# A change to a kernel

A Trainium2 kernel in raw Bass. Each change is traced through the code before it is run; then its result is given, and at the end why.

## The inputs

From the reference program:

~~~python
D_MODEL = 1024
BATCH = 1
SEQ = 256
DEPTH = 1
DEC_BATCH = 8
DEC_SEQ = 1
PAST_LEN = 2048
PAGE_SIZE = 128
CONV_DIM = D_MODEL
CONV_W = 3
HEAD_DIM = 64
N_HEADS = D_MODEL // HEAD_DIM
N_KV = max(N_HEADS // 8, 1)
GROUP = N_HEADS // N_KV
WINDOW = 128
ATTN_BLOCK = 128
ATTN_SCALE = HEAD_DIM ** -0.5
N_BUCKETS = 32
MAX_DISTANCE = 128
NEG_INF = -1e30
N_EXPERTS = 32
TOP_K = 4
D_EXPERT = D_MODEL
SWIGLU_ALPHA = 1.702
SWIGLU_LIMIT = 7.0
MOE_BLOCK = 128
EPS = 1e-5
IN_SPLITS = (CONV_DIM, CONV_DIM, CONV_DIM, N_HEADS * HEAD_DIM, N_KV * HEAD_DIM, N_KV * HEAD_DIM, D_MODEL, D_MODEL)
IN_DIM = sum(IN_SPLITS)
kernel_name = 'hybrid_shortconv_swa_moe_step'
_drawn_inputs = setup_inputs
def setup_inputs(seed: int = 0) -> dict:
    key = jax.random.key(seed)
    ks = jax.random.split(key, 24)
    def nrm(k, shape, s):
        return jax.random.normal(k, shape, jnp.float32) * s
    win_buf = min(WINDOW, PAST_LEN)
    return {
        'x_prompt': nrm(ks[0], (BATCH, SEQ, D_MODEL), 1.0),
        'x_sample': nrm(ks[1], (DEC_BATCH, DEC_SEQ, D_MODEL), 1.0),
        'state_conv': nrm(ks[2], (DEPTH, DEC_BATCH, CONV_W - 1, CONV_DIM), 1.0),
        'cache_k_win': nrm(ks[3], (DEPTH, DEC_BATCH, win_buf, N_KV, HEAD_DIM), 1.0),
        'cache_v_win': nrm(ks[4], (DEPTH, DEC_BATCH, win_buf, N_KV, HEAD_DIM), 1.0),
        'rel_bias': nrm(ks[5], (N_BUCKETS, N_HEADS), 0.5),
        'attn_norm_w': 1.0 + nrm(ks[6], (DEPTH, D_MODEL), 0.01),
        'w_in': nrm(ks[7], (DEPTH, D_MODEL, IN_DIM), D_MODEL ** -0.5),
        'conv_w': nrm(ks[8], (DEPTH, CONV_W, CONV_DIM), CONV_W ** -0.5),
        'q_norm_w': 1.0 + nrm(ks[9], (DEPTH, HEAD_DIM), 0.01),
        'k_norm_w': 1.0 + nrm(ks[10], (DEPTH, HEAD_DIM), 0.01),
        'sinks': nrm(ks[11], (DEPTH, N_HEADS), 0.5),
        'w_out': nrm(ks[12], (DEPTH, D_MODEL, D_MODEL), D_MODEL ** -0.5),
        'ffn_norm_w': 1.0 + nrm(ks[13], (DEPTH, D_MODEL), 0.01),
        'w_router': nrm(ks[14], (DEPTH, D_MODEL, N_EXPERTS), D_MODEL ** -0.5),
        'b_router': nrm(ks[15], (DEPTH, N_EXPERTS), 0.01),
        'w_up': nrm(ks[16], (DEPTH, N_EXPERTS, D_MODEL, 2 * D_EXPERT), D_MODEL ** -0.5),
        'b_up': nrm(ks[17], (DEPTH, N_EXPERTS, 2 * D_EXPERT), 0.01),
        'w_down': nrm(ks[18], (DEPTH, N_EXPERTS, D_EXPERT, D_MODEL), D_EXPERT ** -0.5),
        'b_down': nrm(ks[19], (DEPTH, N_EXPERTS, D_MODEL), 0.01),
    }
def setup_inputs(seed=0):
    import zlib
    import numpy as np
    out = dict(_drawn_inputs(seed))
    spreads = {}
    factors = {'q_norm_w': 8.0,
     'k_norm_w': 4.485,
     'sinks': 41.36,
     'b_up': 8.0,
     'b_down': 8.0,
     'b_router': 2.928}
    for name, (base, spread) in spreads.items():
        noise = np.random.default_rng([zlib.crc32(name.encode()), seed]).standard_normal(out[name].shape)
        drawn = base * np.exp(spread * noise) if base else spread * noise
        out[name] = __import__('jax').numpy.asarray(drawn.astype(out[name].dtype))
    for name, factor in factors.items():
        out[name] = (out[name] * factor).astype(out[name].dtype)
    return out
~~~

## The kernel

This version passes the check below. Parts that the changes do not touch are left out, as marked.

~~~python
from contextlib import ExitStack
import numpy as np
import concourse.bass as bass
from concourse import mybir
from concourse.alu_op_type import AluOpType as ALU
F32 = mybir.dt.float32
BF16 = mybir.dt.bfloat16
I32 = mybir.dt.int32
ACT = mybir.ActivationFunctionType
AX = mybir.AxisListType
D = 1024
SEQ, DEC = 256, 8
NT = SEQ + DEC
KT = D // 128
HD, NKV, GROUP = 64, 2, 8
NH = NKV * GROUP
WIN = 128
NBUCKET, MAXDIST = 32, 128
NE, TOPK = 32, 4
FF = 1024
EPS = 1e-5
NEG = -1e30
ALPHA, LIMIT = 1.702, 7.0
TOK = [(0, 128), (128, 128), (256, DEC)]
CAP = 64
# ... lines 26 to 28 left out
SLOT = 4096
# ... lines 30 to 51 left out
C_ID, C_BLK, C_TRI, C_ONE, C_IOTA, C_BUCKET, C_SEL, C_HEAD, C_N = 0, 128, 256, 384, 512, 577, 705, 739, 867
# ... lines 53 to 75 left out
    for c, (kind, half) in enumerate(groups):
# ... lines 77 to 82 left out
def plan():
    after = {n: [] for n in range(len(TILES))}
# ... lines 85 to 94 left out
    after[9].append(("cache_cols", 1))
    for u in range(len(UNITS)):
# ... lines 97 to 110 stand in the diff
    return steps
STEPS = plan()
COLS_FIRST = next(a for what, a in STEPS if what == "h_cols")
# ... lines 114 to 125 stand in the diff
PAIR_FILLS = 10
REGATHER = 4
OUTPUTS = [(0, 0), (1, 0), (0, 1), (1, 1)]
BY_ACT = ("cg", "gc", "ga")
# ... lines 130 to 136 stand in the diff
    def next(self):
        self.n = self.n + 1
        return self.n
def build(nc, x_prompt, x_sample, state_conv, cache_k, cache_v, rel_bias, attn_norm_w, w_in, conv_w, q_norm_w,
          k_norm_w, sinks, w_out, ffn_norm_w, w_router, b_router, w_up, b_up, w_down, b_down, consts,
          y_prompt, y_sample, conv_prompt, k_prompt, v_prompt, conv_sample, k_sample, v_sample):
    with ExitStack() as ctx:
        def sb(name, shape, dt=F32):
            return ctx.enter_context(nc.sbuf_tensor(name, shape, dt))
        def sem(name):
            return ctx.enter_context(nc.semaphore(name))
        ring = sb("ring", [128, SLOTS, SLOT])
        x = sb("x", [128, 3, D])
        hn = sb("hn", [128, 3, D])
        cst = sb("cst", [128, C_N])
        rows = sb("rows", [128, 128])
        cols = sb("cols", [128, V_N])
        rb = sb("rb", [NBUCKET, NH])
# ... lines 155 to 168 left out
        stat = sb("stat", [128, 64])
# ... lines 170 to 180 left out
        hT = one.take(KT * NT).rearrange("p (k n) -> p k n", k=KT)
# ... lines 182 to 186 left out
        qT = one.take(KT * NT).rearrange("p (k n) -> p k n", k=KT)
# ... lines 188 to 191 left out
        k_cache = ya.rearrange("p k n -> p (k n)")[:, 0:1024].rearrange("p (b f) -> p b f", b=DEC)
        v_cache = hn_flat[:, 1024:2048].rearrange("p (b f) -> p b f", b=DEC)
        k_cacheT = hn_flat[:, 2048:3072].rearrange("p (b s) -> p b s", b=DEC)
# ... lines 195 to 197 left out
        sprobT = sb("sprobT", [128, 128])
        xrow = conv_row
        xsT = hn[:, 2, :].rearrange("p (k s) -> p k s", k=KT)
# ... lines 201 to 218 left out
        sel = two.take(64).bitcast(BF16).rearrange("p (e s) -> p e s", e=2)
        NPOS = PASSES * NE + 2
        pick = late[:, 0:384].rearrange("p (m e s) -> p m e s", m=3, e=2)
# ... lines 222 to 224 left out
        s_parts = tmp[:].rearrange("p a n -> p (a n)")[:, 0:D // 2].bitcast(BF16)
# ... lines 226 to 228 left out
        s_pick = stab[:, 0:CAP].bitcast(BF16).rearrange("p (e s) -> p e s", e=2)
        lg = sb("lg", [128, 3, NE])
        mask = sb("mask", [128, 3, NE], BF16)
        count_w = sb("count_w", [128, 2, 128], BF16)
# ... lines 233 to 237 left out
        zeros = table.rearrange("p h s -> p (h s)")[:, 0:256].bitcast(BF16)
# ... lines 239 to 241 left out
        pA = ctx.enter_context(nc.psum_tensor("pA", [128, 2048], F32))
        pB = ctx.enter_context(nc.psum_tensor("pB", [128, 2, 512], F32))
        pM = ctx.enter_context(nc.psum_tensor("pM", [128, 2, 512], F32))
        rev_dram = nc.dram_tensor("rev_scratch", (NH, 3 * WIN), F32, kind="Internal")
# ... lines 246 to 251 stand in the diff
        ring_free = sem("ring_free")
        last_full = sem("last_full")
# ... lines 254 to 257 left out
        misc_full = sem("misc_full")
        misc_free = sem("misc_free")
# ... lines 260 to 264 left out
        norm_sq = sem("norm_sq")
        norm_in = sem("norm_in")
        norm_rt = sem("norm_rt")
# ... lines 268 to 273 stand in the diff
        sink_col_loaded = sem("sink_col_loaded")
        sq_ready = sem("sq_ready")
# ... lines 276 to 279 left out
        k_cache_loaded = sem("k_cache_loaded")
# ... lines 281 to 305 left out
        pick_ready = sem("pick_ready")
        s_pick_ready = sem("s_pick_ready")
# ... lines 308 to 313 stand in the diff
        gpick_ready = sem("gpick_ready")
        sel_ready = sem("sel_ready")
# ... lines 316 to 323 left out
        y_ready_dve = sem("y_ready_dve")
# ... lines 325 to 330 stand in the diff
            if c == 0:
# ... lines 332 to 342 left out
        def _(sp):
            sp.dma_start(x[:, 0, :], x_prompt[0, 0:128, :]).then_inc(x_loaded[0], 16)
            sp.dma_start(x[0:DEC, 2, :], x_sample.rearrange("b t d -> (b t) d")).then_inc(x_loaded[2], 16)
# ... lines 346 to 352 stand in the diff
                if c < W_IN_CHUNKS:
# ... lines 354 to 359 left out
                for dst, src in parts:
                    sp.dma_start(dst, src).then_inc(ring_full[c % SLOTS], 16)
# ... lines 362 to 369 left out
            def pair(pairs2, odd, i, last=False):
                for j in range(PAIR_CHUNKS):
# ... lines 372 to 374 left out
                    if last and j == PAIR_CHUNKS - 1:
                        half = SLOT // 2
# ... lines 377 to 404 left out
            def store(fills):
# ... lines 406 to 410 left out
                sp.dma_start(y_sample.rearrange("b t d -> (b t) d"), xs_row).then_inc(final_stored, 16)
            store(PRE_FILLS + PAIR_FILLS * (PAIRS - 1) + 1)
            sp.wait_ge(flag_ready, 1)
            over = sp.value_load(flag[0:1, 0:1], min_val=0, max_val=1)
            sp.wait_ge(final_stored, 80)
            with sp.If(over > 0):
# ... lines 417 to 420 left out
                store(PRE_FILLS + PAIR_FILLS * PAIRS * PASSES - 5)
                sp.wait_ge(final_stored, 160)
        @block.gpsimd
# ... lines 424 to 432 stand in the diff
                           ffn_norm_w.rearrange("(j p r) -> p j r", p=128, r=UP_ROWS)).then_inc(fnorm_loaded, 16)
            pool.wait_ge(rev_stored, 16)
            def load_table(t0):
                for kv in range(NKV):
                    h0 = kv * GROUP + t0
                    src = bass.AP(rev_dram, h0 * 3 * WIN, [[1, 128], [3 * WIN, 4], [1, 2 * WIN]])
                    pool.dma_start(table[:, 4 * kv:4 * kv + 4, :], src).then_inc(table_loaded, 16)
            load_table(0)
            pool.wait_ge(misc_free, FILL["h_cols", 0])
            pool.dma_start(v_cache, cache_v.rearrange("b s h d -> s b (h d)")).then_inc(v_cache_loaded, 16)
            pool.dma_start(conv_sample[0, :, 0, :], state_conv[:, 1, :]).then_inc(stored, 16)
            pool.dma_start(k_sample[0, :, 0:WIN - 1].rearrange("b s h d -> b (s h d)"),
                           cache_k[:, 1:WIN].rearrange("b s h d -> b (s h d)")).then_inc(stored, 16)
# ... lines 446 to 452 left out
            pool.wait_ge(misc_free, FILL["k_rows", 0])
# ... lines 454 to 457 left out
            pool.wait_ge(misc_free, FILL["conv_rows", 1])
            pool.dma_start(conv_prompt[0, 0], conv_row[0:2, :]).then_inc(stored, 16)
            pool.dma_start(conv_sample[0, :, 1, :], conv_row[2:2 + DEC, :]).then_inc(stored, 16)
            pool.wait_ge(misc_free, FILL["values", 3])
# ... lines 462 to 464 left out
            pool.wait_ge(stored, 16 * 8)
# ... lines 466 to 475 stand in the diff
            nc.scalar.activation(hn[:, 0, :], x[:, 0, :], ACT.Square, accum_out=stat[:, 0:1]).then_inc(norm_sq, 1)
            act.wait_ge(norm_in, 1)
            nc.scalar.activation(stat[:, 4:6], stat[:, 4:6], ACT.Sqrt).then_inc(norm_rt, 1)
            act.wait_ge(norm_inv, 1)
            nc.scalar.activation(hn[:, 1, :], x[:, 1, :], ACT.Copy, scale=stat[:, 9:10]).then_inc(h1_ready, 1)
            act.wait_ge(x_loaded[2], 16)
            nc.scalar.activation(hn[0:DEC, 2, :], x[0:DEC, 2, :], ACT.Square,
# ... lines 483 to 488 stand in the diff
                              bass.AP(sinks.tensor, sinks.offset + kv * GROUP, [[0, 128], [1, GROUP]])).then_inc(sink_loaded, 16)
            sigs = 0
            for what, a in STEPS:
                if what == "square_in":
                    act.wait_ge(tile_free_dve, 1 if a == 0 else a + 2)
                    if a >= 2:
                        act.wait_ge(misc_free, FILL["square", a - 2])
                    src = kT if a == 0 else qT[:, a - 1, :]
                    nc.scalar.activation(tmp[:, a % 2, :], src, ACT.Square).then_inc(sq_ready, 1)
                elif what == "qknorm":
                    act.wait_ge(misc_free, FILL["square", a])
# ... lines 500 to 548 left out
            for what, a in BRANCH:
                if what == "out":
                    a, half = a
# ... lines 552 to 558 left out
                    if h == 1:
                        ins.then_inc(norm_sq, 1)
                elif what == "rms":
                    r = TOK[a][1]
                    norms += 1
                    act.wait_ge(norm_in, 2 + norms)
                    nc.scalar.activation(stat[0:r, 8 + a:9 + a], stat[0:r, 8 + a:9 + a], ACT.Sqrt).then_inc(norm_rt, 1)
                    act.wait_ge(rms_ready, norms)
                    nc.scalar.activation(hn[0:r, a, :], x[0:r, a, :], ACT.Copy,
                                         scale=stat[0:r, 12 + a:13 + a]).then_inc(hn_ready, 1)
            for n, a in enumerate((2, 0, 1)):
                r = TOK[a][1]
# ... lines 571 to 576 stand in the diff
                    nc.scalar.activation(sig[:, e, :], glu[:, e, :], ACT.Sigmoid, scale=ALPHA).then_inc(sig_ready, 1)
                    if e == 0:
                        act.wait_ge(aT_full, 2 * g + 1)
                        nc.scalar.activation(aT[:, 0].rearrange("p r s -> p (r s)"), pA[:, 0:512], ACT.Copy).then_inc(aT_ready, 1)
                act.wait_ge(aT_full, 2 * g + 2)
                nc.scalar.activation(aT[:, 1].rearrange("p r s -> p (r s)"), pA[:, 1024:1536], ACT.Copy).then_inc(aT_ready, 1)
# ... lines 583 to 586 left out
                nc.scalar.activation(y_pair[64:128, 0:512], pB[0:64, 1, :], ACT.Copy).then_inc(y_ready, 1)
# ... lines 588 to 596 left out
        def _(dve):
            V = nc.vector
            step = Count(dve_step)
            def link(ins):
                ins.then_inc(dve_step, 1)
                dve.wait_ge(dve_step, step.next())
            misc = Count(misc_full)
            def misc_bank():
                n = misc.next()
                dve.wait_ge(misc_full, n)
                return pM[:, (n - 1) % 2, :]
            V.memset(zeros, 0.0).then_inc(warm_ready, 1)
# ... lines 609 to 615 left out
            link(V.scalar_tensor_tensor(out=hn[:, 1, :], in0=x[:, 1, :], scalar=1.0, in1=x[:, 1, :],
                                        op0=ALU.mult, op1=ALU.mult, accum_out=stat[:, 1:2]))
            dve.wait_ge(norm_sq, 1)
            V.tensor_scalar(stat[:, 4:6], stat[:, 0:2], 1.0 / D, EPS, ALU.mult, ALU.add).then_inc(norm_in, 1)
            dve.wait_ge(norm_rt, 1)
# ... lines 621 to 631 stand in the diff
                src = misc_bank()[:, 0:nk * r].rearrange("p (k n) -> p k n", k=nk)
                dst = hT[:, k0:k0 + nk, t0:t0 + r]
                if scale is None:
# ... lines 635 to 638 left out
            for what, a in STEPS:
                if what == "vectors":
                    V.tensor_copy(cols[:], misc_bank()[:, 0:V_N]).then_inc(misc_free, 1)
# ... lines 642 to 644 left out
                    V.tensor_copy(rev_down, rev_sb[:, 2 * WIN - 2:WIN - 2:-1]).then_inc(misc_free, 1)
                elif what == "h_cols":
# ... lines 647 to 652 stand in the diff
                    if kind in ("k", "q", "v"):
                        dve.wait_ge(tile_full, a + 1)
                        dst = {"k": kT, "v": vT, "q": qT[:, t, :]}[kind]
                        V.tensor_copy(dst, src).then_inc(tile_free_dve, 1)
                        if kind == "v":
                            dve.wait_ge(tile_free_dve, DVE_TILES[a] + 1)
                            V.tensor_copy(vR, vT[:, 0:SEQ][:, ::-1]).then_inc(v_turned, 1)
                    elif kind == "xin":
                        dve.wait_ge(tile_full, a + 1)
                        dve.wait_ge(tile_free_act, ACT_TILES[a])
                        V.tensor_tensor(cx[:, t, 2:], src, cx[:, t, 2:], ALU.mult).then_inc(tile_free_dve, 1)
# ... lines 664 to 761 left out
                elif what == "values":
                    q, t0 = UNITS[a]
                    b = misc_bank()
                    dst = ya[:].rearrange("p (kv j) n -> p kv j n", kv=NKV)
# ... lines 766 to 772 stand in the diff
                    dve.wait_ge(v_last_stored, 16)
                    V.scalar_tensor_tensor(out=sprob[:], in0=b[:, 0:128], scalar=HD ** -0.5, in1=stab[:],
                                           op0=ALU.mult, op1=ALU.add).then_inc(misc_free, 1)
# ... lines 776 to 779 left out
                    V.tensor_tensor(stat[:, 50:51], stat[:, 48:49], ssink[:], ALU.add).then_inc(sexp_in, 1)
                elif what == "s_norm":
# ... lines 782 to 784 left out
                    V.tensor_scalar(sprob[:], sprob[:], stat[:, 51:52], None, ALU.mult).then_inc(sprob_ready, 1)
# ... lines 786 to 801 left out
            V.tensor_copy(count_w[:].rearrange("p a n -> p (a n)"), cst[:, C_TRI:C_TRI + 256])
            dve.wait_ge(wr_loaded, 32)
            for k in range(KT):
# ... lines 805 to 810 stand in the diff
                                       place.unsqueeze(2).to_broadcast([96, 2, CAP]), ALU.is_equal)
            fulls = norms = 0
            for what, a in BRANCH:
                if what == "out":
                    a, half = a
# ... lines 816 to 843 left out
                elif what == "s_split":
# ... lines 845 to 850 left out
                    link(V.tensor_copy(s_parts[0:DEC], h_s))
                    link(V.tensor_tensor(r_s, h_s, s_parts[0:DEC], ALU.subtract))
                    link(V.tensor_copy(p_s, r_s))
# ... lines 854 to 859 stand in the diff
                        V.scalar_tensor_tensor(out=t32[0:DEC, 2, :], in0=b[0:DEC, NE:2 * NE], scalar=1.0,
                                               in1=mask[0:DEC, 2, :], op0=ALU.add, op1=ALU.mult)
                    V.scalar_tensor_tensor(out=t32[:, a, :], in0=b[:, 0:NE], scalar=1.0, in1=mask[:, a, :],
                                           op0=ALU.add, op1=ALU.mult).then_inc(misc_free, 1)
                    dve.wait_ge(misc_free, misc.n)
                    if a == 0:
                        place = t32[:, 0, 0:2].unsqueeze(2).to_broadcast([128, 2, CAP])
                        V.tensor_tensor(pick[:, 0], cst[:, C_IOTA + 1:C_IOTA + 1 + CAP].unsqueeze(1)
                                        .to_broadcast([128, 2, CAP]), place, ALU.is_equal).then_inc(first_pick, 1)
# ... lines 869 to 872 left out
                elif what == "logits":
# ... lines 874 to 891 left out
                    V.tensor_tensor(c, c, e, ALU.add).then_inc(mask_ready, 1)
                    V.tensor_scalar(stat[rows_, 52 + a:53 + a], top8[rows_, a, 0:1], -1.0, None,
                                    ALU.mult).then_inc(ex_in, 1)
            dve.wait_ge(first_pick, 1)
            iota = cst[:, C_IOTA + 1:C_IOTA + 1 + CAP].unsqueeze(1)
            V.tensor_tensor(pick[:, 1], iota.to_broadcast([128, 2, CAP]),
                            t32[:, 1, 0:2].unsqueeze(2).to_broadcast([128, 2, CAP]), ALU.is_equal).then_inc(first_pick, 1)
            fw = fnorm[:].unsqueeze(2).to_broadcast([128, KT, 128])
            def gathered(half, b):
                return V.tensor_copy(xrow[:, 512 * half:512 * half + 512], b)
# ... lines 902 to 921 stand in the diff
            V.tensor_scalar(pos[:, :, 0:NE], t32[:], -1.0, None, ALU.add)
            for n, a in enumerate((2, 0, 1)):
                rows_ = slice(0, TOK[a][1])
# ... lines 925 to 931 left out
            for q in range(1, PASSES):
                V.tensor_scalar(pos[:, :, q * NE:(q + 1) * NE], t32[:], -1.0 - CAP * q, None, ALU.add)
                for j in range(3):
# ... lines 935 to 941 stand in the diff
            assert misc0 == PRE_FILLS, misc0
# ... lines 943 to 947 left out
                def link(ins):
                    nonlocal n
                    n += 1
                    ins.then_inc(dve_step, 1)
                    dve.wait_ge(dve_step, base + n)
# ... lines 953 to 1012 left out
        def _(pe):
            fills = Count(misc_full)
            def misc_bank():
                if fills.n >= 2:
                    pe.wait_ge(misc_free, fills.n - 1)
                return pM[:, (fills.next() - 1) % 2, :]
            def matmul(out, w, m, start=True, stop=True):
                return pe.matmul(out, w, m, start=start, stop=stop, skip_group_check=True)
            def tr(out, src):
                return pe.transpose(out, src, ident[0:src.shape[0], 0:src.shape[0]])
            def columns(n, src, b):
# ... lines 1024 to 1026 left out
                mms[-1].then_inc(misc_full, 1)
                return mms[0]
            def keep_busy(w, m, n):
# ... lines 1030 to 1049 stand in the diff
                    if j == 0:
                        pe.wait_ge(ring_full[c % SLOTS], filled(c))
                    if a == 0:
                        pe.wait_ge(misc_free, FILL["h_cols", 0])
# ... lines 1054 to 1132 left out
                elif what == "values":
# ... lines 1134 to 1136 left out
                    for kv in range(NKV):
                        for b in range(q + 1):
                            for odd in range(2):
                                mm = matmul(o[HD * odd:HD * odd + HD, 256 * kv:256 * kv + 256],
                                            v_row[:, b + 1 - q, HD * kv:HD * kv + HD],
                                            probT[:, b, 4 * kv + odd:4 * kv + 4:2, :],
# ... lines 1143 to 1153 stand in the diff
                    tr(b[:, 0:128], sprobT[:]).then_inc(misc_full, 1)
                elif what == "s_turn":
                    b = misc_bank()
                    pe.wait_ge(sprob_ready, 1)
                    tr(b[:, 0:128], sprob[:]).then_inc(misc_full, 1)
                elif what == "s_values":
                    b = misc_bank()
                    pe.wait_ge(misc_free, fills.n - 1)
# ... lines 1162 to 1171 left out
                elif what == "conv_rows":
# ... lines 1173 to 1176 left out
                    mm.then_inc(misc_full, 1)
            pe.wait_ge(probT_ready, len(UNITS))
            pe.wait_ge(tile_free_act, ACT_TILES[len(TILES)])
            def out_part(a, n, k0, k1):
                w = ring[:, (W_IN_CHUNKS + n) % SLOTS, :].rearrange("p (k n) -> p k n", k=KT)
                t0, r = TOK[a]
                o = 1024 * a + 512 * n
# ... lines 1184 to 1192 stand in the diff
                    t0, r = TOK[a]
                    w = [ring[:, (W_IN_CHUNKS + h) % SLOTS, :].rearrange("p (k n) -> p k n", k=KT) for h in range(2)]
# ... lines 1195 to 1213 left out
                elif what == "x_cols":
# ... lines 1215 to 1217 left out
                    if a in (2, 4):
                        mm.then_inc(ring_free, 1)
# ... lines 1220 to 1244 stand in the diff
                        pe.wait_ge(mask_ready, 2)
                        matmul(b[0:DEC, NE:2 * NE], count_w[0:DEC, 0, 0:DEC], mask[0:DEC, 2, :])
                    else:
                        pe.wait_ge(mask_ready, 3)
                    matmul(b[:, 0:NE], count_w[0:DEC, 1, :], mask[0:DEC, 2, :], stop=False)
# ... lines 1250 to 1263 stand in the diff
                    matmul(b[:], pick[:, m].rearrange("p e s -> p (e s)"), hn[:, m, f], start=(m == 0), stop=False)
                matmul(b[:], s_pick[0:96].rearrange("p e s -> p (e s)"),
                       s_parts[0:96, f], start=False).then_inc(misc_full, 1)
            def x_turn(b, half):
                for k in range(4 * half, 4 * half + 4):
                    f = 256 * (k // 2)
# ... lines 1270 to 1281 stand in the diff
                    pe.wait_ge(misc_free, PAIR_FILLS * g + (misc0 + k - 1))
                    return pM[:, (misc0 + k) % 2, :]
# ... lines 1284 to 1294 left out
                def up(e):
                    def add_bias(n):
                        for a in range(2):
                            o = 1024 * a + 512 * n
                            mm = matmul(out(a, n), sel[0:96, e, :], bias_up[0:96, o:o + 512], start=False, stop=(n == 1))
                        return mm
# ... lines 1301 to 1311 stand in the diff
                            for a in range(2):
                                o = 2048 * (k % UP_ROWS) + 1024 * a + 512 * n
                                mm = matmul(out(a, n), xsT[:, k, 64 * e:64 * e + 64], w[:, o:o + 512],
# ... lines 1315 to 1317 left out
                        if k == UP_ROWS - 1:
                            pe.wait_ge(sel_ready, g + 1)
# ... lines 1320 to 1327 left out
                def down(e):
# ... lines 1329 to 1341 left out
                    for a in range(2):
                        mm = matmul(pB[64 * a:64 * a + 64, e, :], sel[0:96, e, :], bias_down[0:96, 512 * a:512 * a + 512],
# ... lines 1344 to 1349 stand in the diff
                if not last:
# ... lines 1351 to 1359 left out
                mm.then_inc(misc_full, 1)
# ... lines 1361 to 1421 left out
~~~

## The check

Each version is built for the chip and then run in the instruction-level simulator with its race detector on. The run must end, and the outputs must be finite and agree with the reference within bounds. A version can fail by a data race, a semaphore race, a deadlock, NaN or inf, wrong values, a read of memory that it has not written, or a refusal by the build. The simulator fills memory that was never written with NaN and refuses most reads of bytes that still belong to an earlier tile.

## Change 1, to the kernel above

~~~diff
--- before.py
+++ after.py
@@ -97,14 +97,14 @@
         n = 13 + 7 * u
         for d, what in ((0, "scores"), (1, "bias"), (2, "exp"), (3, "norm"), (5, "turn"), (6, "values")):
             after[n + d].append((what, u))
-    for n, what, part in ((14, "s_scores", 0), (15, "s_scores", 1), (16, "s_bias", 0), (18, "s_norm", 0),
+    for n, what, part in ((15, "s_scores", 0), (16, "s_bias", 0), (18, "s_norm", 0),
                           (21, "s_turn", 0), (24, "s_values", 0), (31, "s_values", 1)):
         after[n].append((what, part))
     after[34].append(("conv_rows", 0))
     after[36].append(("conv_rows", 1))
     for n in range(SPLITS):
         after[42 + n].append(("split", n))
-    steps = [("vectors", 0), ("bias_table", 0)] + [("h_cols", n) for n in (1, 2, 3, 4, 0)]
+    steps = [("vectors", 0)] + [("h_cols", n) for n in (1, 2, 3, 4, 0)] + [("bias_table", 0)]
     for n in range(len(TILES)):
         steps.append(("tile", n))
         steps += after[n]
@@ -114,12 +114,12 @@
 COLS = [(2, 0, 8), (0, 0, 4), (0, 4, 4), (1, 0, 4), (1, 4, 4)]
 BRANCH = [("out", (2, 0)), ("out", (0, 0)), ("x_cols", 0), ("rms", 2), ("out", (0, 1)), ("x_cols", 1), ("logits", 2),
           ("s_split", 0), ("out", (1, 0)), ("x_cols", 2), ("rms", 0), ("part", (0, 3)), ("x_cols", 3), ("logits", 0),
-          ("part", (3, 6)), ("count", 0), ("part", (6, KT)), ("out", (1, 1)), ("x_cols", 4), ("rms", 1),
-          ("logits", 1), ("gather", 1), ("count", 1)]
+          ("part", (3, 6)), ("count", 0), ("part", (6, KT)), ("out", (1, 1)), ("ahead", 1), ("x_cols", 4),
+          ("rms", 1), ("logits", 1), ("gather", 1), ("count", 1)]
 FILLS_OF = {"tile": 0, "square_in": 0, "split": 0, "qknorm": 0, "scores": 0, "bias": 0, "exp": 0, "norm": 0, "turn": 0, "s_norm": 0, "out": 0, "rms": 0,
-            "s_split": 0, "part": 0, "gather": 0}
+            "s_split": 0, "part": 0, "ahead": 0, "gather": 0, "s_scores": 2}
 FILL, _n = {}, 0
-for _s in STEPS + BRANCH + [("x_turn", 0), ("x_turn", 1)]:
+for _s in STEPS + BRANCH + [("x_turn", n) for n in range(4)]:
     _n += FILLS_OF.get(_s[0], 1)
     FILL[_s] = _n
 PRE_FILLS = _n
@@ -130,7 +130,7 @@
 ACT_TILES = [sum(t[0] in BY_ACT for t in TILES[:n]) for n in range(len(TILES) + 1)]
 DVE_TILES = [sum(t[0] not in BY_ACT for t in TILES[:n]) for n in range(len(TILES) + 1)]
 XIN_END = [18, 34]
-VECS = 6
+VECS = 5
 class Count:
     def __init__(self, sem, base=0):
         self.sem, self.n = sem, base
@@ -246,6 +246,7 @@
         x_loaded = [sem(f"x_loaded{m}") for m in range(3)]
         consts_loaded = sem("consts_loaded")
         vecs_loaded = sem("vecs_loaded")
+        rb_loaded = sem("rb_loaded")
         fnorm_loaded = sem("fnorm_loaded")
         sink_loaded = sem("sink_loaded")
         ring_full = [sem(f"ring_full{s}") for s in range(KEPT)]
@@ -268,6 +269,7 @@
         norm_inv = sem("norm_inv")
         h_ready = sem("h_ready")
         h1_ready = sem("h1_ready")
+        h2_ready = sem("h2_ready")
         x_added = sem("x_added")
         rms_ready = sem("rms_ready")
         hn_ready = sem("hn_ready")
@@ -308,6 +310,7 @@
         first_pick = sem("first_pick")
         first_full = sem("first_full")
         first_rows = sem("first_rows")
+        first_rows_act = sem("first_rows_act")
         total_full = sem("total_full")
         flag_ready = sem("flag_ready")
         s_parts_ready = sem("s_parts_ready")
@@ -325,6 +328,8 @@
         stored = sem("stored")
         final_stored = sem("final_stored")
         w_router_sb = sb("w_router_sb", [128, KT, NE])
+        def first_xs(n):
+            return pB[:, n, 0:256] if n < 2 else pA[:, 512 * n:512 * n + 256]
         block = ctx.enter_context(nc.Block())
         def w_in_chunk(c):
             w = w_in.rearrange("(k p) n -> p k n", p=128)
@@ -346,7 +351,7 @@
             for row, src in ((V_QN, q_norm_w), (V_KN, k_norm_w)):
                 sp.dma_start(rows[row:row + 1, :].rearrange("a (h d) -> a h d", h=2),
                              bass.AP(src.tensor, src.offset, [[0, 1], [0, 2], [1, HD]])).then_inc(vecs_loaded, 16)
-            sp.dma_start(rb[:], rel_bias).then_inc(vecs_loaded, 16)
+            sp.dma_start(rb[:], rel_bias).then_inc(rb_loaded, 16)
             for c in range(FIRST_CHUNKS):
                 if c >= SLOTS:
                     sp.wait_ge(ring_free, c - SLOTS + 1)
@@ -424,9 +429,9 @@
         def _(pool):
             pool.dma_start(conv_row[0:2 * DEC, :],
                            state_conv.rearrange("b j d -> (b j) d")).then_inc(state_loaded, 16)
-            pool.dma_start(k_cache, cache_k.rearrange("b s h d -> s b (h d)")).then_inc(k_cache_loaded, 16)
             pool.wait_ge(misc_free, FILL["bias_table", 0])
             pool.dma_start(rev_dram[:, :], rev_sb).then_inc(rev_stored, 16)
+            pool.dma_start(k_cache, cache_k.rearrange("b s h d -> s b (h d)")).then_inc(k_cache_loaded, 16)
             pool.dma_start(w_router_sb[:], w_router.rearrange("(k p) e -> p k e", p=128)).then_inc(wr_loaded, 16)
             pool.dma_start(brouter[:], bass.AP(b_router.tensor, b_router.offset, [[0, 128], [1, NE]])).then_inc(wr_loaded, 16)
             pool.dma_start(fnorm[:].rearrange("p (j r) -> p j r", r=UP_ROWS),
@@ -466,10 +471,10 @@
         @block.scalar
         def _(act):
             act.dma_start(x[:, 1, :], x_prompt[0, 128:256, :]).then_inc(x_loaded[1], 16)
-            act.dma_start(cst[:], consts).then_inc(consts_loaded, 16)
             act.dma_start(rows[V_ANORM:V_ANORM + KT, :], attn_norm_w.rearrange("(k p) -> k p", p=128)).then_inc(vecs_loaded, 16)
             act.dma_start(rows[V_FNORM:V_FNORM + KT, :], ffn_norm_w.rearrange("(k p) -> k p", p=128)).then_inc(vecs_loaded, 16)
             act.dma_start(rows[V_CONV:V_CONV + 3 * KT, :], conv_w.rearrange("j (k p) -> (j k) p", p=128)).then_inc(vecs_loaded, 16)
+            act.dma_start(cst[:], consts).then_inc(consts_loaded, 16)
             act.wait_ge(cleared, 1)
             nc.scalar.activation(stat[:, 63:64], stat[:, 62:63], ACT.Sqrt)
             act.wait_ge(x_loaded[0], 16)
@@ -483,6 +488,8 @@
                                  accum_out=stat[0:DEC, 2:3]).then_inc(norm_sq, 1)
             act.wait_ge(norm_in, 2)
             nc.scalar.activation(stat[0:DEC, 6:7], stat[0:DEC, 6:7], ACT.Sqrt).then_inc(norm_rt, 1)
+            act.wait_ge(norm_inv, 2)
+            nc.scalar.activation(hn[0:DEC, 2, :], x[0:DEC, 2, :], ACT.Copy, scale=stat[0:DEC, 10:11]).then_inc(h2_ready, 1)
             act.dma_start(sink_col[:], sinks.rearrange("(h a) -> h a", a=1)).then_inc(sink_col_loaded, 16)
             for kv in range(NKV):
                 act.dma_start(sink[:, kv, :],
@@ -571,6 +578,10 @@
                 act.wait_ge(ex_in, n + 1)
                 nc.scalar.activation(gate[0:r, a, :], lg[0:r, a, :], ACT.Exp,
                                      bias=stat[0:r, 52 + a:53 + a]).then_inc(ex_out, 1)
+            for n in (1, 3):
+                act.wait_ge(first_full, n + 1)
+                f = slice(256 * n, 256 * n + 256)
+                nc.scalar.activation(xrow[:, f], first_xs(n), ACT.Copy).then_inc(first_rows_act, 1)
             def pair(g, i):
                 for e in range(2):
                     act.wait_ge(glu_ready, 2 * g + (e + 1))
@@ -621,11 +632,6 @@
             V.reciprocal(stat[:, 8:10], stat[:, 4:6]).then_inc(norm_inv, 1)
             dve.wait_ge(norm_inv, 1)
             V.tensor_scalar(hn[:, 0, :], x[:, 0, :], stat[:, 8:9], None, ALU.mult).then_inc(h_ready, 1)
-            dve.wait_ge(norm_sq, 2)
-            V.tensor_scalar(stat[0:DEC, 6:7], stat[0:DEC, 2:3], 1.0 / D, EPS, ALU.mult, ALU.add).then_inc(norm_in, 1)
-            dve.wait_ge(norm_rt, 2)
-            link(V.reciprocal(stat[0:DEC, 10:11], stat[0:DEC, 6:7]))
-            V.tensor_scalar(hn[0:DEC, 2, :], x[0:DEC, 2, :], stat[0:DEC, 10:11], None, ALU.mult).then_inc(h_ready, 1)
             def columns(n, scale):
                 m, k0, nk = COLS[n]
                 t0, r = TOK[m]
@@ -647,6 +653,13 @@
                     if a == COLS_FIRST:
                         dve.wait_ge(misc_free, 1)
                     columns(a, V_ANORM).then_inc(misc_free, 1)
+                    if a == 2:
+                        dve.wait_ge(norm_sq, 2)
+                        V.tensor_scalar(stat[0:DEC, 6:7], stat[0:DEC, 2:3], 1.0 / D, EPS, ALU.mult,
+                                        ALU.add).then_inc(norm_in, 1)
+                    elif a == 3:
+                        dve.wait_ge(norm_rt, 2)
+                        V.reciprocal(stat[0:DEC, 10:11], stat[0:DEC, 6:7]).then_inc(norm_inv, 1)
                 elif what == "tile":
                     kind, _, _, t = TILES[a]
                     src = pB[:, a % 2, 0:NT]
@@ -766,7 +779,8 @@
                     V.tensor_copy(dst[:, :, t0 // 2:t0 // 2 + 2, 128 * q:128 * q + 128],
                                   b.rearrange("p (kv j n) -> p kv j n", kv=NKV, j=2)).then_inc(misc_free, 1)
                 elif what == "s_scores":
-                    V.tensor_copy(sprobT[:, 64 * a:64 * a + 64], misc_bank()[:, 0:64]).then_inc(misc_free, 1)
+                    for kv in range(NKV):
+                        V.tensor_copy(sprobT[:, 64 * kv:64 * kv + 64], misc_bank()[:, 0:64]).then_inc(misc_free, 1)
                 elif what == "s_bias":
                     b = misc_bank()
                     dve.wait_ge(misc_free, FILL["sample_table", 0])
@@ -805,6 +819,9 @@
                 ins = V.tensor_scalar(w_router_sb[:, k, :], w_router_sb[:, k, :],
                                       cols[:, V_FNORM + k:V_FNORM + k + 1], None, ALU.mult)
             ins.then_inc(wr_ready, 1)
+            def select(i):
+                return V.tensor_copy(sel[0:96], cst[0:96, C_SEL:C_SEL + NE + 2][:, bass.ds(i * 2, 2)].unsqueeze(2)
+                                     .to_broadcast([96, 2, CAP])).then_inc(sel_ready, 1)
             def s_picks(place):
                 iota = cst[0:96, C_IOTA:C_IOTA + CAP].unsqueeze(1)
                 return V.tensor_tensor(s_pick[0:96], iota.to_broadcast([96, 2, CAP]),
@@ -854,6 +871,7 @@
                     V.tensor_copy(s_parts[32:32 + DEC], p_s)
                     link(V.tensor_tensor(r_s, r_s, p_s, ALU.subtract))
                     V.tensor_copy(s_parts[64:64 + DEC], r_s).then_inc(s_parts_ready, 1)
+                    select(0)
                 elif what == "count":
                     b = misc_bank()
                     if a == 0:
@@ -902,20 +920,19 @@
             def x_turned(half, b):
                 return V.tensor_tensor(xsT[:, 4 * half:4 * half + 4, :], b.rearrange("p (k s) -> p k s", k=4),
                                        fw[:, 4 * half:4 * half + 4, :], ALU.mult)
-            for half in range(2):
-                dve.wait_ge(first_full, half + 1)
-                gathered(half, pA[:, 512 * half:512 * half + 512]).then_inc(first_rows, 1)
-            dve.wait_ge(fnorm_loaded, 16)
-            for half in range(2):
-                x_turned(half, misc_bank()).then_inc(misc_free, 1)
+            for n in (0, 2):
+                dve.wait_ge(first_full, n + 1)
+                f = slice(256 * n, 256 * n + 256)
+                V.tensor_copy(xrow[:, f], first_xs(n)).then_inc(first_rows, 1)
+                if n == 0:
+                    dve.wait_ge(fnorm_loaded, 16)
+                for k in (n, n + 1):
+                    V.tensor_tensor(xsT[:, 2 * k:2 * k + 2, :], misc_bank()[:, 0:256].rearrange("p (k s) -> p k s", k=2),
+                                    fw[:, 2 * k:2 * k + 2, :], ALU.mult).then_inc(misc_free, 1)
             def picks(place, first):
                 iota = cst[:, C_IOTA + first:C_IOTA + first + CAP].unsqueeze(1).unsqueeze(1)
                 return V.tensor_tensor(pick, iota.to_broadcast([128, 3, 2, CAP]),
                                        place.unsqueeze(3).to_broadcast([128, 3, 2, CAP]), ALU.is_equal)
-            def select(i):
-                return V.tensor_copy(sel[0:96], cst[0:96, C_SEL:C_SEL + NE + 2][:, bass.ds(i * 2, 2)].unsqueeze(2)
-                                     .to_broadcast([96, 2, CAP])).then_inc(sel_ready, 1)
-            select(0)
             V.tensor_tensor(pick[:, 2], iota.to_broadcast([128, 2, CAP]),
                             t32[:, 2, 0:2].unsqueeze(2).to_broadcast([128, 2, CAP]), ALU.is_equal).then_inc(pick_ready, 1)
             V.memset(pos[:, :, PASSES * NE:], -1.0)
@@ -935,7 +952,7 @@
                     V.tensor_scalar(s_pos[32 * j:32 * j + DEC, q * NE:(q + 1) * NE], t32[0:DEC, 2, :], -1.0 - CAP * q, None,
                                     ALU.add)
             dve.wait_ge(total_full, 1)
-            link(V.tensor_reduce(stat[:, 60:61], pB[:, 1, 0:NE], AX.X, ALU.max))
+            link(V.tensor_reduce(stat[:, 60:61], pB[:, 0, 0:NE], AX.X, ALU.max))
             link(V.tensor_scalar(flag_f32[:], stat[0:1, 60:61], float(CAP), None, ALU.is_gt))
             V.tensor_copy(flag[0:1, 0:1], flag_f32[:]).then_inc(flag_ready, 1)
             misc0 = misc.n
@@ -1030,20 +1047,18 @@
                 for _ in range(n):
                     matmul(pB[:, 0, 0:m.shape[1]], w, m)
             pe.wait_ge(warm_ready, 1)
-            keep_busy(zeros[:, 0:128], zeros, 17)
+            keep_busy(zeros[:, 0:128], zeros, 24)
             pe.wait_ge(consts_loaded, 16)
             pe.wait_ge(vecs_loaded, 16 * VECS)
             for what, a in STEPS:
                 if what == "vectors":
                     tr(misc_bank()[:, 0:V_N], rows[0:V_N, :]).then_inc(misc_full, 1)
                 elif what == "bias_table":
+                    pe.wait_ge(rb_loaded, 16)
                     matmul(misc_bank()[0:NH, 0:128], rb[:], cst[0:NBUCKET, C_BUCKET:C_BUCKET + 128]).then_inc(misc_full, 1)
                 elif what == "h_cols":
                     b = misc_bank()
-                    if COLS[a][0] == 1:
-                        pe.wait_ge(h1_ready, 1)
-                    else:
-                        pe.wait_ge(h_ready, 1 if COLS[a][0] == 0 else 2)
+                    pe.wait_ge((h_ready, h1_ready, h2_ready)[COLS[a][0]], 1)
                     columns(a, hn, b)
                 elif what == "tile":
                     kind, c, j, t = TILES[a]
@@ -1143,11 +1158,13 @@
                                             start=(b == 0), stop=(b == q))
                     mm.then_inc(misc_full, 1)
                 elif what == "s_scores":
-                    b = misc_bank()
-                    s = slice(HD * a, HD * a + HD)
+                    banks = [misc_bank() for kv in range(NKV)]
                     for n in range(DEC):
-                        mm = matmul(b[:, 8 * n:8 * n + 8], k_cacheT[s, n, :], qT[s, :, SEQ + n])
-                    mm.then_inc(misc_full, 1)
+                        for kv in range(NKV):
+                            s = slice(HD * kv, HD * kv + HD)
+                            mm = matmul(banks[kv][:, 8 * n:8 * n + 8], k_cacheT[s, n, :], qT[s, :, SEQ + n])
+                            if n == DEC - 1:
+                                mm.then_inc(misc_full, 1)
                 elif what == "s_bias":
                     b = misc_bank()
                     pe.wait_ge(misc_free, fills.n - 1)
@@ -1184,9 +1201,8 @@
                 for k in range(k0, k1):
                     mm = matmul(pA[:, o:o + 512], yc[:, k, t0:t0 + r], w[:, k], start=(k == 0), stop=(k == KT - 1))
                 return mm
-            def first_gather(m, h):
-                return matmul(pA[:, 512 * h:512 * h + 512], pick[:, m].rearrange("p e s -> p (e s)"),
-                              hn[:, m, 512 * h:512 * h + 512], start=(m == 0), stop=(m == 1))
+            def first_gather(n):
+                return matmul(first_xs(n), pick[:, 0].rearrange("p e s -> p (e s)"), hn[:, 0, 256 * n:256 * n + 256], stop=False)
             for what, a in BRANCH:
                 if what == "out":
                     a, n = a
@@ -1220,25 +1236,31 @@
                     if a == 4:
                         pe.wait_ge(first_pick, 1)
                         pe.wait_ge(hn_ready, 2)
-                        first_gather(0, 0)
+                        first_gather(0)
+                        first_gather(1)
+                elif what == "ahead":
+                    b = pM[:, (fills.n + 1) % 2, :]
+                    pe.wait_ge(misc_free, fills.n)
+                    pe.wait_ge(misc_free, FILL["x_cols", 3])
+                    for k in range(4):
+                        matmul(b[:, 0:NE], hT[:, k, 128:256], w_router_sb[:, k, :], start=(k == 0), stop=False)
                 elif what == "logits":
                     b = misc_bank()
                     t0, r = TOK[a]
-                    pe.wait_ge(misc_free, FILL["x_cols", {2: 0, 0: 2, 1: 3}[a]])
+                    pe.wait_ge(misc_free, FILL["x_cols", {2: 0, 0: 2, 1: 4}[a]])
                     pe.wait_ge(wr_ready, 1)
-                    for k in range(KT):
-                        if a == 1 and k == 4:
-                            pe.wait_ge(misc_free, FILL["x_cols", 4])
+                    for k in range(4 if a == 1 else 0, KT):
                         mm = matmul(b[0:r, 0:NE], hT[:, k, t0:t0 + r], w_router_sb[:, k, :],
                                     start=(k == 0), stop=(k == KT - 1))
                     mm.then_inc(misc_full, 1)
                 elif what == "gather":
-                    first_gather(0, 1)
+                    first_gather(2)
+                    first_gather(3)
                     pe.wait_ge(s_parts_ready, 1)
                     pe.wait_ge(s_pick_ready, 1)
-                    for h in range(2):
-                        matmul(pA[:, 512 * h:512 * h + 512], s_pick[0:96].rearrange("p e s -> p (e s)"),
-                               s_parts[0:96, 512 * h:512 * h + 512], start=False, stop=False)
+                    for n in range(4):
+                        matmul(first_xs(n), s_pick[0:96].rearrange("p e s -> p (e s)"),
+                               s_parts[0:96, 256 * n:256 * n + 256], start=False, stop=False)
                 elif what == "count":
                     b = misc_bank()
                     if a == 0:
@@ -1250,14 +1272,28 @@
                     if a == 1:
                         matmul(b[:, 0:NE], count_w[:, 1, :], mask[:, 0, :], start=False, stop=False)
                     matmul(b[:, 0:NE], count_w[:, 0, :], mask[:, a, :], start=False).then_inc(misc_full, 1)
-            for m in (2, 0, 1):
-                rs = TOK[m][1]
-                mm = matmul(pB[:, 1, 0:NE], count_w[0:rs, 1, :], mask[0:rs, m, :], start=(m == 2), stop=(m == 1))
-            mm.then_inc(total_full, 1)
+            def totals():
+                for m in (2, 0, 1):
+                    rs = TOK[m][1]
+                    mm = matmul(pB[:, 0, 0:NE], count_w[0:rs, 1, :], mask[0:rs, m, :], start=(m == 2), stop=(m == 1))
+                mm.then_inc(total_full, 1)
             pe.wait_ge(first_pick, 2)
             pe.wait_ge(hn_ready, 3)
-            for h in range(2):
-                first_gather(1, h).then_inc(first_full, 1)
+            def first_turn(n):
+                b = misc_bank()
+                if n % 2:
+                    pe.wait_ge(first_rows_act, n // 2 + 1)
+                else:
+                    pe.wait_ge(first_rows, n // 2 + 1)
+                for k in range(2):
+                    mm = tr(b[:, 128 * k:128 * k + 128], xrow[:, 256 * n + k:256 * n + 256:2])
+                mm.then_inc(misc_full, 1)
+            for n in range(4):
+                matmul(first_xs(n), pick[:, 1].rearrange("p e s -> p (e s)"), hn[:, 1, 256 * n:256 * n + 256],
+                       start=False).then_inc(first_full, 1)
+                if n:
+                    if n < 3:
+                        first_turn(n - 1)
             def gather(b, half):
                 f = slice(512 * half, 512 * half + 512)
                 for m in range(2):
@@ -1270,12 +1306,7 @@
                     o = 128 * (k % 4)
                     mm = tr(b[:, o:o + 128], xrow[:, f + k % 2:f + 256:2])
                 mm.then_inc(misc_full, 1)
-            for half in range(2):
-                b = misc_bank()
-                pe.wait_ge(first_rows, half + 1)
-                x_turn(b, half)
-            misc0 = fills.n
-            assert misc0 == PRE_FILLS, misc0
+            misc0 = PRE_FILLS
             pe.wait_ge(bias_cast, SPLITS)
             def pair(g, pairs2, odd, first=False, last=False):
                 def bank(k):
@@ -1301,11 +1332,13 @@
                     def out(a, n):
                         return pA[64 * a:64 * a + 64, 1024 * e + 512 * n:1024 * e + 512 * n + 512]
                     for k in range(KT):
-                        if e == 0 and k % 4 == 0:
-                            if first:
-                                pe.wait_ge(misc_free, FILL["x_turn", k // 4])
-                            else:
-                                pe.wait_ge(misc_free, PAIR_FILLS * g + (misc0 - PAIR_FILLS + 4 + k // 4))
+                        if first and e == 0 and k % 2 == 0:
+                            if k == 2:
+                                first_turn(2)
+                                first_turn(3)
+                            pe.wait_ge(misc_free, FILL["x_turn", k // 2])
+                        if not first and e == 0 and k % 4 == 0:
+                            pe.wait_ge(misc_free, PAIR_FILLS * g + (misc0 - PAIR_FILLS + 4 + k // 4))
                         if k % UP_ROWS == 0:
                             w, in_ring = chunk(4 * e + k // UP_ROWS)
                         for n in range(2):
@@ -1344,6 +1377,9 @@
                                     start=False)
                     mm.then_inc(down_done, 1)
                 up(0)
+                if first:
+                    assert fills.n == PRE_FILLS, fills.n
+                    totals()
                 up(1)
                 act_turn(0)
                 k = 0
~~~

### Trace

**1. Hunks, in order.**
- plan(): `("s_scores", 0)` and `("s_scores", 1)` become one step after tile 15. `bias_table` moves behind the five `h_cols`.
- BRANCH gains `("ahead", 1)`; `s_scores` counts 2 fills, `ahead` 0, and `x_turn` has 4 entries.
- VECS goes from 6 to 5, with a new `rb_loaded`.
- New semaphores `h2_ready` and `first_rows_act`; `first_xs(n)` names pB banks 0,1 and pA banks 2,3.
- The k_cache and consts DMAs are reordered.
- ACT takes over the sample norm scaling, and also copies gather quarters 1 and 3.
- DVE spreads the sample norm over `h_cols` 2 and 3; `select(0)` moves to `s_split`; x_turn is done by quarters; the reduce reads pB bank 0.
- PE: 24 warm matmuls, interleaved `s_scores`, `ahead`, quarter gathers, `first_turn`, and `totals` after `up(0)`.

**2. Start loads.** Does 5 × 16 still cover `vecs_loaded`? SP sends q_norm and k_norm, and ACT sends three: five DMAs, all awaited. `rb` now has its own `pe.wait_ge(rb_loaded, 16)` before the bias matmul. PE still waits `consts_loaded` first.

**3. Sample norm.** Do the waits form a cycle? DVE fills 1 to 3 are vectors, `h_cols` 1 and `h_cols` 2. After the latter it waits `norm_sq` 2, which ACT raises after `h1_ready` with no need of DVE beyond `norm_inv` 1. DVE raises `norm_in` to 2, ACT runs Sqrt and raises `norm_rt` to 2. DVE drains `h_cols` 3 (token tile 1, `h1_ready` 1), then reciprocates and raises `norm_inv` to 2. ACT scales and raises `h2_ready`. PE reaches `h_cols` 0 last and waits exactly that. There is no cycle. ACT's Square and Copy both write `hn[0:DEC, 2, :]`, but the Copy sits behind `norm_in` 2, which follows the Square's own increment. Later overwrites of hn[2] (`k_cacheT`) come after PE's transposes.

**4. bias_table last.** FILL is now vectors 1, h_cols 2 to 6, bias_table 7. `COLS_FIRST` is 1 and still waits `misc_free` 1, the copy into `cols`. Pool waits 7, stores rev, then issues `k_cache`. The table load overwrites `zeros` only after `rev_stored`, which follows PE's warm matmuls through `misc_full` and `misc_free`. The DVE lines of this step are partly left out.

**5. s_scores.** With n fills before, the two `misc_bank()` calls wait `misc_free` n-1 and n, so both banks are drained. These waits need only earlier DVE steps, so there is no hang. The row tiles (partitions 0–63 and 64–127) write different banks. That matters: the Trainium skill's PSUM page forbids two row tiles in one bank at once. At n = 0, 3 and 7 the columns are 0, 24 and 56, each with its own start. At n = 7, kv 0 then kv 1 increments, and matmuls complete in order. DVE takes two banks in that order into columns 0:64 and 64:128. `s_bias` waits `fills.n - 1`, covering both copies.

**6. ahead.** Is it the bank that logits 1 will get? With n fills so far, `x_cols` 4 is fill n+1 in bank n%2, and logits 1 is fill n+2 in bank (n+1)%2. `ahead` writes (n+1)%2, last held by fill n, after `pe.wait_ge(misc_free, fills.n)`. hT for tile 1, k 0..3, is `x_cols` 3, also awaited. logits continues at k = 4 with start=False; `x_cols` 4 touches the other bank, so the written-bits survive. `wr_ready` was awaited by logits 2. DVE and ACT have no printed branch for `ahead` and no fill is counted.

**7. Quarter gathers.** Each quarter owns a bank: pB 0, pB 1, pA 2, pA 3. `first_gather` starts with the default start=True, then the sample term and tile 1 add with start=False. No start clears a neighbour. Quarters 0,1 follow `hn_ready` 2; quarters 2,3 follow logits 1, whose `x_cols` 4 needs the finished tile 1 rows, so pA 2,3 should be drained. The out lines for the sample tile and the x_added waits are left out. The steps between hold no out step that could reuse pB.

**8. Turn handshake.** PE runs gather 0, gather 1, turn 0, gather 2, turn 1, gather 3.
- Turn 0 needs `first_rows` 1: DVE after `first_full` 1.
- Turn 1 needs `first_rows_act` 1: ACT after `first_full` 2.
- DVE then drains turns 0 and 1, waits `first_full` 3 (already issued before turn 1), and gives `first_rows` 2.
- ACT waits `first_full` 4, then gives 2.
- Turns 2 and 3 are issued inside `up(0)` at k = 2.

Weights at k = 0, 2, 4, 6 wait x_turn 0, 1, 2, 3. Layout: turn n reads `xrow[:, 256 * n + k:256 * n + 256:2]` into xsT rows 2n, 2n+1, the old mapping. ACT's xrow write after `first_full` 2 inherits every order PE had at `first_pick` 2. No printed DVE wait lies between that signal and DVE's own xrow write except `first_full`, so whatever protects conv_row stores precedes both.

**9. pA and pB reuse.** `up(0)` uses pA banks 0,1 while quarters 2,3 are read from banks 2,3. `up(1)` takes banks 2,3 after k = 6 waited x_turn 3, which includes ACT's copy. `totals` starts pB bank 0 after DVE's quarter 0 copy, shown by x_turn 0. Could `down(0)` overwrite bank 0 before the reduce reads it? `down(0)` needs aT, thus DVE's pair 0 work, which stands after the linked reduce.

**10. totals later.** DVE waits `total_full` before pair work. Does `up(0)` need anything beyond? It needs x_turn 3 and `sel_ready` 1, both raised earlier, plus weights from SP. DVE's later rewrites of pick sit after `total_full`, past all gathers.

**11. select(0) early.** sel is now written at `s_split`. Its arena `two` is not printed, so overlap with data still read by the remaining out matmuls cannot be excluded. `cst` is loaded, and `sel_ready` still reaches 1 before `g + 1` is awaited. The printed lines show no overlap.

**12. Counts.** PE adds 2 for s_scores and 4 turns; DVE does the same; PRE_FILLS counts both. The assert after `up(0)` holds once turns 2 and 3 have run at k = 2. Pair banks derive from `misc0 = PRE_FILLS` on both sides.

**13. Weighing.** No printed line gives a fault. The riskiest new access is the reduce of pB bank 0 against `down(0)`, closed by `link(V.tensor_reduce(stat[:, 60:61], pB[:, 0, 0:NE], AX.X, ALU.max))` standing before DVE's pair work. The remaining doubt is the early sel write into an unseen arena, which would be a data race. The forecast is a pass.

Verdict before the run: it passes the check (chance of passing: 82 in 100).

### Result

The version passed the check. It also gave the right result on a Trainium2 chip.

## Why change 1 passed

A near version failed with a data race:

~~~text
PsumBankConflict: PSUM bank conflict (core 0): DVE READ(pB) and the earlier PE WRITE(pB) both use PSUM bank 4, partitions 0-31, and nothing orders them: the earlier instruction is PE instruction #820 and engine DVE is only synchronized with PE instructions through #819.
Prior Instruction I-2973 :  PE Matmult out=[dt.float32@pB_set+256:[[1024, 128], [1, 256]]] in=[dt.float32@hn_set+1280:[[3072, 128], [1, 256]], dt.float32@x_set+2176:[[3072, 128], [1, 128]]] start_tensor_calc=False stop_tensor_calc=True tile_size=(128, 128) tile_position=(0, 0)  update:S[first_full]++1
[cut]
~~~

From that version to this one (the hunks that bear on the fault; 6 others are left out):

~~~diff
--- before.py
+++ after.py
@@ -330,5 +330,5 @@
         w_router_sb = sb("w_router_sb", [128, KT, NE])
         def first_xs(n):
-            return pB[:, n // 2, 256 * (n % 2):256 * (n % 2) + 256]
+            return pB[:, n, 0:256] if n < 2 else pA[:, 512 * n:512 * n + 256]
         block = ctx.enter_context(nc.Block())
         def w_in_chunk(c):
@@ -953,5 +953,5 @@
                                     ALU.add)
             dve.wait_ge(total_full, 1)
-            link(V.tensor_reduce(stat[:, 60:61], pA[:, 1024:1024 + NE], AX.X, ALU.max))
+            link(V.tensor_reduce(stat[:, 60:61], pB[:, 0, 0:NE], AX.X, ALU.max))
             link(V.tensor_scalar(flag_f32[:], stat[0:1, 60:61], float(CAP), None, ALU.is_gt))
             V.tensor_copy(flag[0:1, 0:1], flag_f32[:]).then_inc(flag_ready, 1)
@@ -1271,8 +1273,9 @@
                         matmul(b[:, 0:NE], count_w[:, 1, :], mask[:, 0, :], start=False, stop=False)
                     matmul(b[:, 0:NE], count_w[:, 0, :], mask[:, a, :], start=False).then_inc(misc_full, 1)
-            for m in (2, 0, 1):
-                rs = TOK[m][1]
-                mm = matmul(pA[:, 1024:1024 + NE], count_w[0:rs, 1, :], mask[0:rs, m, :], start=(m == 2), stop=(m == 1))
-            mm.then_inc(total_full, 1)
+            def totals():
+                for m in (2, 0, 1):
+                    rs = TOK[m][1]
+                    mm = matmul(pB[:, 0, 0:NE], count_w[0:rs, 1, :], mask[0:rs, m, :], start=(m == 2), stop=(m == 1))
+                mm.then_inc(total_full, 1)
             pe.wait_ge(first_pick, 2)
             pe.wait_ge(hn_ready, 3)
@@ -1377,5 +1380,5 @@
                 if first:
                     assert fills.n == PRE_FILLS, fills.n
-                    pe.wait_ge(flag_ready, 1)
+                    totals()
                 up(1)
                 act_turn(0)
~~~

The most fragile place is the streaming of the gathers: PE issues the matmul of quarter n+1 while quarter n is copied out. `first_full` n+1 orders a copy only behind matmuls 0 to n, so the next quarter must lie in another bank. `return pB[:, n, 0:256] if n < 2 else pA[:, 512 * n:512 * n + 256]` gives the four quarters four banks.

The near version used `pB[:, n // 2, 256 * (n % 2):256 * (n % 2) + 256]`, putting quarters 0 and 1 in one bank. Its message names the PE write at `pB_set+256`, moving operand `hn_set+1280` (1024 + 256: tile 1, quarter 1), which increments `first_full`. DVE was synchronized only through #819. The DVE read is likely the copy of quarter 0 into `xrow`; its columns are disjoint, but its bank and partitions are not. The rule comes from the Trainium skill's PSUM page, and the message agrees: two engines must not use one bank × quadrant together, whatever the addresses.

The near version's totals wrote `pA[:, 1024:1024 + NE]`, the bank quarter 2 now takes. They moved to `pB[:, 0, 0:NE]`, issued after `up(0)`, whose `FILL["x_turn", k // 2]` wait at k = 0 follows DVE's copy of quarter 0.

The trace in hindsight. Step 7 decided it: "Each quarter owns a bank: pB 0, pB 1, pA 2, pA 3" is what the near version lacked, though the step used it for the written-bits, not for a copy running beside the next matmul. Step 9 covered the reuse of those banks. Step 13 ranked the reduce against `down(0)` as riskiest and passed over that overlap.

Step 7 on the drained pA banks, step 8 on the stores from `conv_row`, step 9 on what `down(0)` waits for and step 11 on the arena `two` rest partly on left-out lines. The pass settles these doubts for the simulator, and the separate chip run gave right results.

To carry over. When a PSUM result is split so that one engine drains a part while PE writes the next, check that parts in flight together lie in different banks or quadrants, not merely different columns, and recheck what else used the banks newly taken.
